# A change to a kernel

A Trainium2 kernel in raw Bass. Each change is traced through the code before it is run; then its result is given, and at the end why.

## The inputs

From the reference program:

~~~python
D_MODEL = 1024
BATCH = 1
SEQ = 256
DEPTH = 2
N_META = 16
LRU_WIDTH = D_MODEL
LRU_HEADS = 4
LRU_BLOCK = LRU_WIDTH // LRU_HEADS
LRU_C = 8.0
CONV_WIDTH = 4
GDN_HEADS = 8
GDN_HEAD_DIM = 128
GDN_WIDTH = GDN_HEADS * GDN_HEAD_DIM
GDN_CHUNK = 64
AB_SPLITS = (LRU_WIDTH, 2 * LRU_WIDTH, 2 * LRU_WIDTH + 3 * GDN_WIDTH,
             2 * LRU_WIDTH + 4 * GDN_WIDTH, 2 * LRU_WIDTH + 4 * GDN_WIDTH + GDN_HEADS)
AB_IN_COLS = 2 * LRU_WIDTH + 4 * GDN_WIDTH + 2 * GDN_HEADS
AB_MIX_WIDTH = LRU_WIDTH + GDN_WIDTH
S5_GROUP = 16
S5_STATE = 64
S5_GROUPS = D_MODEL // S5_GROUP
N_EXPERTS = 64
TOP_K = 8
N_GROUPS = 8
TOPK_GROUPS = 4
EXPERT_FF = 256
SHARED_FF = 256
ROUTED_SCALE = 2.5
ALPHA = (2.0 * DEPTH) ** 0.25
BETA = (8.0 * DEPTH) ** -0.25
N_EVEN = (DEPTH + 1) // 2
N_ODD = DEPTH // 2
LN_EPS = 1e-5
NORM_EPS = 1e-6
kernel_name = 'hybrid_rglru_gdn_s5_moe_deepnorm'
~~~

The reference program's inputs, by name, type and shape:

~~~text
x: float32 [1, 256, 1024]
meta_tokens: float32 [16, 1024]
ab_w_in: float32 [1, 1024, 6160]
ab_conv_w: float32 [1, 4, 1024]
ab_conv_b: float32 [1, 1024]
lru_w_r: float32 [1, 4, 256, 256]
lru_b_r: float32 [1, 1024]
lru_w_i: float32 [1, 4, 256, 256]
lru_b_i: float32 [1, 1024]
lru_lambda: float32 [1, 1024]
gdn_conv_w: float32 [1, 4, 3072]
gdn_a_log: float32 [1, 8]
gdn_dt_bias: float32 [1, 8]
gdn_norm_w: float32 [1, 128]
ab_w_out: float32 [1, 2048, 1024]
s5_lambda_re: float32 [1, 64, 64]
s5_lambda_im: float32 [1, 64, 64]
s5_log_dt: float32 [1, 64]
s5_b_re: float32 [1, 64, 64, 16]
s5_b_im: float32 [1, 64, 64, 16]
s5_c_re: float32 [1, 64, 16, 64]
s5_c_im: float32 [1, 64, 16, 64]
s5_d: float32 [1, 1024]
s5_w_out: float32 [1, 1024, 2048]
moe_w_router: float32 [2, 1024, 64]
moe_router_bias: float32 [2, 64]
moe_w_gate: float32 [2, 64, 1024, 256]
moe_w_up: float32 [2, 64, 1024, 256]
moe_w_down: float32 [2, 64, 256, 1024]
moe_shared_w_gate: float32 [2, 1024, 256]
moe_shared_w_up: float32 [2, 1024, 256]
moe_shared_w_down: float32 [2, 256, 1024]
ln_mix_g: float32 [2, 1024]
ln_mix_b: float32 [2, 1024]
ln_ffn_g: float32 [2, 1024]
ln_ffn_b: float32 [2, 1024]
~~~

## The kernel

This version passes the check below. Parts that the changes do not touch are left out, as marked.

~~~python
import math
from contextlib import ExitStack
import numpy as np
import concourse.bass as bass
from concourse import mybir
ALU = mybir.AluOpType
ACT = mybir.ActivationFunctionType
AX_X = mybir.AxisListType.X
F32 = mybir.dt.float32
I32 = mybir.dt.int32
U32 = mybir.dt.uint32
P = 128
# ... lines 13 to 15 left out
T = META + SEQ
DC = D // P
DEPTH = 2
# ... lines 19 to 36 left out
E = 64
# ... lines 38 to 41 left out
FF = 256
FC = FF // P
# ... lines 44 to 47 left out
GROUPS = 8
TOP_GROUPS = 4
# ... lines 50 to 73 left out
def times_loaded(layer, j, among=range(E)):
# ... lines 75 to 83 left out
def view(t, at, *dims):
    flat, names = t[:, at:at + math.prod(dims)], "abcd"[:len(dims)]
# ... lines 86 to 95 left out
class Chain:
    def __init__(self, eng, sem):
        self.eng, self.sem, self.n = eng, sem, 0
    def done(self, ins):
        ins.then_inc(self.sem, 1)
# ... lines 101 to 117 left out
    link(v.scalar_tensor_tensor(out=w, in0=w, scalar=2.0, in1=e, op0=ALU.mult, op1=ALU.mult))
# ... lines 119 to 124 left out
        link(v.scalar_tensor_tensor(out=out, in0=out, scalar=log1p_coef(k), in1=w2, op0=ALU.add, op1=ALU.mult))
def log1p_end(v, link, out, w):
    link(v.scalar_tensor_tensor(out=out, in0=out, scalar=1.0, in1=w, op0=ALU.add, op1=ALU.mult))
def in_projection(nc, k, ctx, mem):
# ... lines 129 to 134 left out
    hT, ring, ones = mem["hT"], mem["dense"], mem["ones"]
    with ExitStack() as inner:
        sem = inner.enter_context(Signals(nc))
# ... lines 138 to 152 left out
        loaded, h_loaded = sem("inproj_loaded"), [sem(f"h_pair{i}_loaded") for i in range(4)]
# ... lines 154 to 181 left out
        with nc.Block(no_gpsimd_drain=True) as block:
            @block.sync
            def _(sp):
# ... lines 185 to 196 left out
                for dst, name in ((conv_w, "conv_w"), (conv_b, "conv_b"), (w_bd, "w_bd")):
                    sp.dma_start(dst[:], k[name]).then_inc(loaded, 16)
# ... lines 199 to 207 left out
                for n in range(SLOTS_IN, N):
# ... lines 209 to 214 left out
                    if n == 32:
                        sp.wait_ge(kept, 16)
                        for i in range(8):
                            src = k["s5_cf_dram"].rearrange("b a x (g s) -> b g (a x) s", g=2)[i // 2, i % 2]
                            sp.dma_start(smem["s5_wide"][16 * i:16 * i + 16].rearrange("p a x s -> p (a x) s"),
                                         src.unsqueeze(0).broadcast_to([16, DC * 2 * STEP, STATES])).then_inc(spread, 16)
# ... lines 221 to 223 left out
            def _(pe):
                for n in range(N):
                    if n == 4:
                        pe.wait_ge(loaded, 48)
# ... lines 228 to 271 left out
            def _(act):
# ... lines 273 to 279 left out
                act.wait_ge(loaded, 48)
                act.wait_ge(mem["consts_loaded"], 16 * 11)
                for n in range(N + 2):
# ... lines 283 to 285 left out
                    if n < N:
                        m, src = IN_ORDER[n], ps[place(n) % 4][:, 0:T]
                        act.wait_ge(proj_done, place(n) + 1)
                        if n in conv_at:
# ... lines 290 to 294 left out
                            if m < 24:
                                act.activation(qkv[:, m, :], cin[:, cs % 4, 0:T], ACT.Identity,
                                               scale=conv_w[:, m, 0:1]).then_inc(started, 1)
                            else:
                                act.activation(xa[:, m - 32, :], cin[:, cs % 4, 0:T], ACT.Identity,
                                               scale=conv_w[:, m - 8, 0:1], bias=conv_b[:, m - 32:m - 31]).then_inc(started, 1)
# ... lines 301 to 312 left out
                    if n % 2 == 0 and 4 <= n < 36:
# ... lines 314 to 318 left out
                        act.activation(nrm[:, i % 2, :], sums[i % 2][:, 0:T], ACT.Sqrt, scale=float(P) if q else 1.0,
                                       bias=eps[:, q:q + 1]).then_inc(rooted, 1)
# ... lines 321 to 332 left out
                    if n == 7:
# ... lines 334 to 336 left out
                        act.activation(s1, s1, ACT.Exp, scale=-1.0).then_inc(decay_exp, 1)
                        step.done(act.activation(l8[:, 1, :], mem["lru_lam"][:], ACT.Abs))
                        act.activation(l8[:, 1, :], l8[:, 1, :], ACT.Exp, scale=-1.0).then_inc(decay_exp, 1)
# ... lines 340 to 359 left out
            def _(dve):
# ... lines 361 to 365 left out
                dve.wait_ge(loaded, 48)
                dve.wait_ge(mem["consts_loaded"], 16 * 11)
                hp, lam, link = mem["head_par"], mem["lru_lam"], step.done
                def head_decays(n):
# ... lines 370 to 379 left out
                    else:
                        for t0, w in CHUNKS:
                            ins = dve.tensor_tensor_scan(G[:, t0:t0 + w], s1[:, t0:t0 + w], s0[:, t0:t0 + w], 0.0,
                                                         ALU.mult, ALU.add)
                        ins.then_inc(decayed, 1)
# ... lines 385 to 417 left out
def group_mixers(nc, k, ctx, mem):
# ... lines 419 to 424 left out
    with ExitStack() as inner:
        sem = inner.enter_context(Signals(nc))
        sb = lambda name, shape: inner.enter_context(nc.sbuf_tensor(name, shape, F32))
# ... lines 428 to 434 left out
        X = view(upper, GATE_UP_5 - DC * P, 4, 4, HALF)
# ... lines 436 to 448 left out
        S = flat_values[:, 0:HEADS * P].rearrange("p (h d) -> p h d", h=HEADS)
# ... lines 450 to 452 left out
        c8, hT, norm_w = mem["c8"], mem["hT"], mem["norm_w"]
# ... lines 454 to 485 left out
        with nc.Block(no_gpsimd_drain=True) as block:
# ... lines 487 to 511 left out
            def _(pe):
# ... lines 513 to 667 left out
                def project(m, q):
# ... lines 669 to 677 left out
                    if q == 0 and m % 4 == 3:
                        pe.wait_ge(projected, m + 1)
                        pe.sem_inc(half_used[m // 4], 1)
# ... lines 681 to 730 left out
            def _(act):
                for i in range(16):
                    act.wait_ge(s_lg, i + 1)
                    act.activation(gates[:, i, :], bank[2 + i % 2][:, 0:T], ACT.Sigmoid,
                                   bias=mem["lru_b"][:, i:i + 1]).then_inc(s_gate, 1)
# ... lines 736 to 745 left out
                for c in range(DC):
                    act.wait_ge(s_u, c + 1)
                    act.activation(lru_t[:, c, :], gates[:, c, :], ACT.Tanh, scale=c8[:, c:c + 1]).then_inc(s_th, 1)
                act.wait_ge(s_th, DC)
                for c in range(DC):
                    act.activation(gates[:, c, :], gates[:, c, :], ACT.Exp, scale=c8[:, c:c + 1]).then_inc(s_th, 1)
# ... lines 752 to 761 left out
                def roots(i):
# ... lines 763 to 770 left out
                    act.activation(o_rt[0:n, cc, hs], o_sq[0:n, cc, hs], ACT.Sqrt, scale=1.0 / P,
                                   bias=mem["eps"][0:n, 0:1]).then_inc(s_rt, 1)
                for i, (lv, s) in enumerate(work):
# ... lines 774 to 786 left out
                    if i % 3 == 0 and 0 < i <= 3 * DC:
                        c = i // 3 - 1
                        act.wait_ge(s_m, c + 1)
                        act.activation(lru_t[:, c, :], lru_t[:, c, :], ACT.Sqrt, scale=-1.0).then_inc(s_sqrt, 1)
# ... lines 791 to 831 left out
            def _(dve):
# ... lines 833 to 901 left out
                def state_in(i):
# ... lines 903 to 909 left out
                    link(dve.tensor_tensor(sh, sh, egl[:, cc, 4 * half:4 * half + 4].unsqueeze(2).broadcast_to([P, 4, P]),
                                           ALU.mult))
                    dve.tensor_tensor(sh, sh, src, ALU.add).then_inc(s_sc, 1)
                for i, (lv, s) in enumerate(work):
# ... lines 914 to 916 left out
                    if lv == 0:
                        rows = slice(0, P) if s < 4 else slice(0, META)
                        idb = (ident2[:] if s < 4 else ident[rows, rows]).unsqueeze(1).broadcast_to([rows.stop, nh, w])
# ... lines 920 to 949 left out
                def rhs_in(i):
# ... lines 951 to 955 left out
                    link(dve.tensor_tensor(rr, bank[half][:].rearrange("p (h d) -> p h d", h=4),
                                           nbeg[:, cc, 4 * half:4 * half + 4].unsqueeze(2).broadcast_to([P, 4, P]),
# ... lines 958 to 960 left out
                def scale_rows(i):
# ... lines 962 to 968 left out
                    dve.tensor_tensor(o_rows[0:n, half].rearrange("p (h d) -> p h d", h=4),
                                      bank[out_bank(i)][0:n, :].rearrange("p (h d) -> p h d", h=4),
                                      rt.unsqueeze(2).broadcast_to([n, 4, P]), ALU.mult).then_inc(s_on, 1)
# ... lines 972 to 1012 left out
def expert_slot(mem, j):
# ... lines 1014 to 1019 left out
    return mem["gate_up_5"][:], dense[:, size:size + FC * D]
def gate_up_weights(mem, j):
    return expert_slot(mem, j)[0].rearrange("p (c n) -> p c n", c=DC)
def down_weights(mem, j):
    return expert_slot(mem, j)[1].rearrange("p (c n) -> p c n", c=FC)
# ... lines 1025 to 1030 left out
def load_down_half(sp, k, mem, layer, e, j, half):
    part = slice(half * BLOCK, (half + 1) * BLOCK)
    ready = (mem["down_low_ready"], mem["down_ready"])[half][SLOT_OF[j]]
    sp.dma_start(down_weights(mem, j)[:, :, part],
                 k["moe_down"][layer, e].rearrange("p (c n) -> p c n", c=FC)[:, :, part]).then_inc(ready, 16)
def load_down(sp, k, mem, layer, e, j):
    sp.dma_start(expert_slot(mem, j)[1], k["moe_down"][layer, e]).then_inc(mem["down_ready"][SLOT_OF[j]], 16)
EXPERT_CONSTS = ("sort_par", "unit_first", "spread_pos", "slot_id", "tok", "pair_base")
def load_router(sp, k, mem, layer):
    loaded = mem["router_loaded"]
    sp.dma_start(mem["router_w"][:], k["router_w"][layer]).then_inc(loaded, 16)
    sp.dma_start(mem["router_b"][:], k["router_b"][layer:layer + 1, :].broadcast_to([P, E])).then_inc(loaded, 16)
    sp.dma_start(mem["after"][:], k["after"]).then_inc(loaded, 16)
    sp.dma_start(mem["lower"][:], k["lower"]).then_inc(loaded, 16)
# ... lines 1045 to 1052 left out
def shared_weights(mem):
    ring = mem["dense"]
    return ring[:, 0], ring[:, 1].rearrange("p c n -> p (c n)")[:, 0:FC * D].rearrange("p (c n) -> p c n", c=FC)
# ... lines 1056 to 1060 left out
def load_first_experts(sp, k, mem, layer, js=range(FIXED)):
# ... lines 1062 to 1065 left out
def layer_norm(mem, sem, sb):
    hN, acc, ones, ln, eps = mem["hT"], mem["acc"], mem["ones"], mem["ln_par"], mem["eps"]
# ... lines 1068 to 1076 left out
    def scalar(act):
        for c in range(DC):
            act.wait_ge(centred, c + 1)
            act.activation(sq[:, c, :], hN[:, c, :], ACT.Square).then_inc(squared, 1)
        act.wait_ge(sq_summed, 1)
        act.activation(rstd[:], sqs[:, 0:T], ACT.Ln, scale=1.0 / D, bias=eps[:, 2:3]).then_inc(logged, 1)
        act.wait_ge(logged, 1)
        act.activation(rstd[:], rstd[:], ACT.Exp, scale=-0.5).then_inc(rooted, 1)
        for c in range(DC):
            gain, shift = (ln[:, (2 + i) * DC + c:(2 + i) * DC + c + 1] for i in range(2))
            act.wait_ge(scaled, c + 1)
            act.activation(hN[:, c, :], hN[:, c, :], ACT.Identity, scale=gain, bias=shift).then_inc(out, 1)
    def vector(dve):
        dve.tensor_scalar(mean[:], sums[:, 0:T], 1.0 / D, None, ALU.mult).then_inc(meaned, 1)
        dve.wait_ge(meaned, 1)
        for c in range(DC):
            dve.tensor_tensor(hN[:, c, :], acc[:, c, :], mean[:], ALU.subtract).then_inc(centred, 1)
        dve.wait_ge(rooted, 1)
        for c in range(DC):
            dve.tensor_tensor(hN[:, c, :], hN[:, c, :], rstd[:], ALU.mult).then_inc(scaled, 1)
# ... lines 1097 to 1099 left out
def expert_exchange(nc, mem, layer, held):
    W = T - first_token(layer)
    sem = held.enter_context(Signals(nc, f"x{layer}_"))
    sb = lambda name, shape, dt=F32: held.enter_context(nc.sbuf_tensor(f"x{layer}_{name}", shape, dt))
    ex = {"xg": sb("xg", [P, 2, D]), "selw": sb("selw", [P, AHEAD, P]), "gsb": sb("gsb", [P, 2, W]), "hit": sb("hit", [P, W]),
          "sg": sb("sg", [P, 4, W]), "idf": sb("idf", [P, 1]), "idx": sb("idx", [P, 4, 1], I32)}
    for name in ("xg_zero", "going", "unit_selected", "rows_broadcast", "gates_in", "scatter_ready", "index_summed",
                 "index_ready"):
        ex[name] = sem(name)
    ex["gathered"] = [sem("gathered_even"), sem("gathered_odd")]
    ex["sh_gu"], ex["sh_act"], ex["sh_mul"] = sem("sh_gate_up"), sem("sh_silu"), sem("sh_gated")
    if layer == DEPTH - 1:
# ... lines 1112 to 1118 stand in the diff
    for c in cs:
        mm = pe.matmul(bank[:, 0:W], w_gu[:, c, q * FF + m * P:q * FF + (m + 1) * P], hN[:, c, :],
                       start=(c == 0), stop=(c == DC - 1))
    if cs[-1] == DC - 1:
        mm.then_inc(ex["sh_gu"], 1)
def shared_silu(act, mem, ex, banks, m, W):
    act.wait_ge(ex["sh_gu"], m + 1)
    act.activation(mem["shared_act"][:, m, 0:W], banks[m][:, 0:W], ACT.Silu).then_inc(ex["sh_act"], 1)
def shared_gate(dve, mem, ex, banks, m, W):
    dve.wait_ge(ex["sh_act"], m + 1)
    dve.wait_ge(ex["sh_gu"], FC + m + 1)
    held = mem["shared_act"][:, m, 0:W]
    dve.tensor_tensor(held, held, banks[FC + m][:, 0:W], ALU.mult).then_inc(ex["sh_mul"], 1)
def is_wide(i):
    return int(len(UNITS[i]) == 4)
def select_unit(dve, mem, ex, i, shift):
    dve.tensor_scalar(ex["selw"][:, i % AHEAD, :], mem["spread_pos"][:, is_wide(i), :], shift, None,
                      ALU.is_equal).then_inc(ex["unit_selected"], 1)
def spread_unit(pe, mem, ex, i, banks, W):
    pe.wait_ge(ex["unit_selected"], i + 1)
    selw, pg = ex["selw"][:, i % AHEAD, :], mem["pg"]
    pe.matmul(banks[0][:, 0:W], selw[0:E], pg[0:E, 0:W], start=True, stop=True)
    pe.matmul(banks[1][:, 0:W], selw[E:], pg[E:, 0:W], start=True, stop=True).then_inc(ex["rows_broadcast"], 1)
def gates_in(act, ex, i, banks, W):
    act.wait_ge(ex["rows_broadcast"], i + 1)
    if i >= 2:
# ... lines 1145 to 1154 stand in the diff
                             op0=ALU.is_equal, op1=ALU.mult, accum_out=ex["idf"][:]).then_inc(ex["index_summed"], 1)
    dve.wait_ge(ex["index_summed"], i + 1)
    if i >= 4:
        dve.wait_ge(ex["gathered"][i % 2], 16 * ((i - 4) // 2 + 1))
    dve.tensor_scalar_add(ex["idx"][:, i % 4, :], ex["idf"][:], OUTSIDE).then_inc(ex["index_ready"], 1)
def gather(pool, mem, ex, i):
    pool.wait_ge(ex["index_ready"], i + 1)
    pool.sem_inc(ex["going"], 1)
# ... lines 1163 to 1166 left out
def norm_and_route(nc, k, mem, layer, ex):
    first, tiles = first_token(layer), token_tiles(layer)
    W, NT = T - first, len(tiles)
    hN, ident, pg, ones, ln, eps = mem["hT"][:, :, first:], mem["ident"], mem["pg"], mem["ones"], mem["ln_par"], mem["eps"]
    with ExitStack() as inner:
        sem = inner.enter_context(Signals(nc, f"r{layer}_"))
        sb = lambda name, shape, dt=F32: inner.enter_context(nc.sbuf_tensor(f"r{layer}_{name}", shape, dt))
        bank = mem["bank"]
        sums, sqs, lg_ps, bias_ps, sc_ps, rank_ps, both_ps = (bank[b] for b in (4, 5, 6, 7, 0, 5, 3))
        row_ps = [bank[b] for b in (1, 2, 3, 7, 1, 2)]
        sh_ps = [bank[b] for b in (6, 4, 5, 3)]
        spread_ps = ((bank[1], bank[2]), (bank[7], bank[0]))
        key_ps, sort_ps = bank[5], bank[3]
        sq, mean, rstd = mem["acc"][:, :, 0:W], sb("mean", [P, W]), sb("rstd", [P, W])
# ... lines 1181 to 1187 stand in the diff
        bi, mb, mr = (sb(n, [P, NT, E]) for n in ("bi", "mb", "mr"))
# ... lines 1189 to 1196 stand in the diff
        keys, above, at_rank = (sb(n, [E, E]) for n in ("keys", "above", "at_rank"))
        row, rank2 = sb("row", [1, E]), sb("rank2", [P, 1])
        sort = mem["sort_par"]
        key_off, number, ranks, twice, extras = (sort[:, a:b] for a, b in (
            (0, 1), (1, 2), (2, 2 + E), (2 + E, 2 + E + P), (2 + E + P, 2 + 2 * E + P)))
        ahead, warm = halves_ahead(layer), sb("warm", [1, 1])
        loaded, gu_ready = mem["router_loaded"], mem["shared_gate_up_ready"]
        meaned, centred, squared, sq_summed, sd_ready, rooted, scaled, out = (sem(n) for n in (
            "meaned", "centred", "squared", "sq_summed", "deviation", "rooted", "scaled", "normed"))
        weighed, biased, bias_in, logits, logit_in, scored = (sem(n) for n in (
            "weights_scaled", "bias_summed", "bias_in", "logits_summed", "logits_scaled", "scored"))
        score_turned, rows_t, rows_c, stored = sem("scores_turned"), sem("rows_turned"), sem("rows_copied"), mem["rows_stored"]
        step_s, selected, gated, ranked, masked, placed = (sem(n) for n in (
# ... lines 1210 to 1216 stand in the diff
            @block.sync
            def _(sp):
# ... lines 1219 to 1224 stand in the diff
            def _(pool):
                pool.memset(ex["xg"][:], 0.0).then_inc(ex["xg_zero"], 1)
                pool.wait_ge(loaded, 64 * (layer + 1))
                pool.tensor_tensor(wg[:], wr[:], ln[:, 4 * layer * DC:(4 * layer + 1) * DC].unsqueeze(2).broadcast_to(
                    [P, DC, E]), ALU.mult).then_inc(weighed, 1)
                for tt, (t0, n) in enumerate(tiles):
                    pool.wait_ge(rows_c, NT + tt + 1)
                    pool.dma_start(mem["rows_dram"][t0:t0 + n, :], row_tile(tt)[0:n]).then_inc(stored, 16)
                pool.wait_ge(stored, 16 * sum(len(token_tiles(la)) for la in range(layer + 1)))
# ... lines 1234 to 1253 stand in the diff
                mm.then_inc(score_turned, 1)
                def turn_rows(i):
                    half, tt = divmod(i, NT)
                    t0, n = tiles[tt]
                    pe.wait_ge(out, 4 * half + 4)
                    if i == 3:
                        pe.wait_ge(bias_in, 1)
                    elif i >= 4:
                        pe.wait_ge(rows_c, i - 3)
                    for c in range(4):
                        mm = pe.transpose(row_ps[i][0:n, c * P:(c + 1) * P], hN[:, 4 * half + c, t0:t0 + n], ident[:])
                    mm.then_inc(rows_t, 1)
                for i in range(2 * NT):
                    turn_rows(i)
                pe.wait_ge(selected, 1)
                for tt, (t0, n) in enumerate(tiles):
                    mm = pe.matmul(rank_ps[0:E, 0:W], sel[0:n, tt, :], after[0:n, tt, 0:W],
                                   start=(tt == 0), stop=(tt == NT - 1))
# ... lines 1272 to 1274 left out
                for tt, (t0, n) in enumerate(tiles):
                    mm = pe.transpose(both_ps[:, t0:t0 + n], sg2[0:n, tt].rearrange("p q e -> p (q e)"), ident[0:n, 0:n])
                mm.then_inc(ranked, 1)
                pe.wait_ge(placed, 2)
                pe.wait_ge(rows_c, 2 * NT)
                for i in range(2):
                    spread_unit(pe, mem, ex, i, spread_ps[i], W)
# ... lines 1282 to 1298 stand in the diff
                def normal(c):
                    act.wait_ge(scaled, c + 1)
                    act.activation(hN[:, c, :], hN[:, c, :], ACT.Identity, scale=gain(c), bias=shift(c)).then_inc(out, 1)
                for c in range(DC):
                    act.wait_ge(centred, c + 1)
                    act.activation(sq[:, c, :], hN[:, c, :], ACT.Square).then_inc(squared, 1)
# ... lines 1305 to 1318 stand in the diff
                    dst = row_tile(tt)[0:n].rearrange("p (r c q) -> p c q r", r=DC, c=DC)[:, 4 * half:4 * half + 4]
                    act.copy(dst, src).then_inc(rows_c, 1)
                act.wait_ge(ranked, 2)
                act.copy(maskT[:], both_ps[0:E, 0:W]).then_inc(masked, 1)
                act.copy(pg[E:, 0:W], both_ps[E:, 0:W]).then_inc(placed, 1)
                for i in range(2):
                    gates_in(act, ex, i, spread_ps[i], W)
                for m in range(min(ahead, FC)):
                    shared_silu(act, mem, ex, sh_ps, m, W)
            @block.vector
            def _(dve):
                step = Chain(dve, step_s)
                link = step.done
                dve.tensor_scalar(mean[:], sums[:, 0:W], 1.0 / D, None, ALU.mult).then_inc(meaned, 1)
                dve.wait_ge(meaned, 1)
# ... lines 1334 to 1348 stand in the diff
                link(dve.tensor_tensor(bi[:], sc, rb[:].unsqueeze(1).broadcast_to([P, NT, E]), ALU.add))
# ... lines 1350 to 1374 stand in the diff
                for tt in range(NT):
                    ins = dve.match_replace(out=mr[:, tt, :], in_to_replace=t8[:, tt, :], in_values=mb[:, tt, :],
                                            imm_value=-3e30)
                link(ins)
                dve.tensor_tensor(sel, mr[:], mb[:], ALU.not_equal).then_inc(selected, 1)
                dve.wait_ge(selected, 1)
                link(dve.tensor_tensor(gt, sc, sel, ALU.mult))
                link(dve.tensor_reduce(ws[:], gt, AX_X, ALU.add))
                link(dve.reciprocal(ws[:], ws[:]))
                link(dve.tensor_scalar(ws[:], ws[:], SCALE, None, ALU.mult))
                dve.tensor_tensor(gt, gt, ws[:].unsqueeze(2).broadcast_to([P, NT, E]), ALU.mult).then_inc(gated, 1)
# ... lines 1386 to 1390 left out
                dve.scalar_tensor_tensor(out=pg[0:E, 0:W], in0=rank_ps[0:E, 0:W], scalar=1.0, in1=maskT[:],
                                         op0=ALU.add, op1=ALU.mult).then_inc(placed, 1)
                dve.wait_ge(placed, 2)
                link(dve.tensor_reduce(cm[:], pg[0:E, 0:W], AX_X, ALU.max))
# ... lines 1395 to 1407 stand in the diff
                link(dve.tensor_copy(rank2[:], sort_ps[:, 2 * E:2 * E + 1]))
                dve.tensor_scalar(mem["unit_shift"][:], mem["unit_first"][:, 0:len(UNITS)], rank2[:, 0:1], None, ALU.add)
                link(dve.tensor_tensor(row[:], sort_ps[0:1, E:2 * E], extras[0:1], ALU.add))
                link(dve.tensor_reduce(rank2[0:1], row[:], AX_X, ALU.max))
                dve.tensor_copy(mem["count"][:], rank2[0:1]).then_inc(maxed, 1)
                dve.wait_ge(ex["rows_broadcast"], 2)
                link(dve.scalar_tensor_tensor(out=pg[0:E, 0:W], in0=maskT[:], scalar=extra[:, 0:1], in1=pg[0:E, 0:W],
                                              op0=ALU.mult, op1=ALU.add))
                for m in range(ahead - FC):
                    shared_gate(dve, mem, ex, sh_ps, m, W)
def experts(nc, k, mem, layer, ex, out=None):
    acc, ident, pg = mem["acc"], mem["ident"], mem["pg"]
    shift, xg, sg = mem["unit_shift"], ex["xg"], ex["sg"]
    gate_in, idf_ok, gathered = ex["gates_in"], ex["index_summed"], ex["gathered"]
    first, last, N = first_token(layer), layer == DEPTH - 1, len(UNITS)
    W = T - first
    PIECES = 2 * FC if last else DC
    total, out_rows = rows_of(mem["acc"], 2), rows_of(mem["hT"], 2)
    with ExitStack() as inner:
        sem = inner.enter_context(Signals(nc, f"e{layer}_"))
        sb = lambda name, shape, dt=F32: inner.enter_context(nc.sbuf_tensor(f"e{layer}_{name}", shape, dt))
# ... lines 1429 to 1432 left out
        sl, ac, aT, ys = sb("sl", [P, FF]), sb("ac", [P, FF]), sb("aT", [P, FC, P]), view(mem["route_consts"], 0, D)
        gu_ready, dn_ready = mem["gate_up_ready"], mem["down_ready"]
        sh_dn, sh_out = sem("sh_down"), sem("sh_out")
        hN, shared_act = mem["hT"][:, :, first:], mem["shared_act"][:, :, 0:W]
# ... lines 1437 to 1443 left out
        sh_ps, ahead = (None, bank[7], y0b, y1b), halves_ahead(layer)
# ... lines 1445 to 1453 left out
        with nc.Block(no_gpsimd_drain=not last) as block:
            @block.sync
            def _(sp):
                def experts_after(i):
# ... lines 1458 to 1477 left out
                    if i == SHARED_UNIT:
                        sp.wait_ge(ex["sh_gu"], 2 * FC)
# ... lines 1480 to 1498 left out
            def _(pe):
# ... lines 1500 to 1513 left out
                def gate_up(i):
                    n = P // len(UNITS[i])
                    for j in UNITS[i]:
                        if j in IN_HALVES:
                            pe.wait_ge(mem["gate_up_low_ready"][SLOT_OF[j]], times_loaded(layer, j, IN_HALVES))
                        else:
                            pe.wait_ge(gu_ready[SLOT_OF[j]], times_loaded(layer, j))
# ... lines 1521 to 1524 left out
                    for c in range(DC):
                        for j in UNITS[i] if c == DC // 2 else ():
                            if j in IN_HALVES:
                                pe.wait_ge(gu_ready[SLOT_OF[j]], times_loaded(layer, j))
# ... lines 1529 to 1554 left out
                def turn_act(i):
# ... lines 1556 to 1558 left out
                    for f in range(FC):
                        mm = pe.transpose(atb[:, f * P:(f + 1) * P], ac[:, f * P:(f + 1) * P], ident[:])
                    mm.then_inc(at, 1)
                def down(i):
# ... lines 1563 to 1571 left out
                    for h, yb in enumerate((y0b, y1b)):
# ... lines 1573 to 1575 left out
                        for f in range(FC):
                            for e, j in enumerate(UNITS[i]):
                                mm = pe.matmul(yb[e * n:(e + 1) * n, :], aT[:, f, e * n:(e + 1) * n],
                                               down_weights(mem, j)[:, f, h * BLOCK:(h + 1) * BLOCK],
                                               start=(f == 0), stop=(f == FC - 1))
                        mm.then_inc((dn_low, dn)[h], 1)
                def shared_down():
                    pe.wait_ge(mem["shared_down_ready"], 16 * (layer + 1))
                    for m in range(PIECES):
# ... lines 1585 to 1587 left out
                        for c in range(FC):
                            if last:
                                mm = pe.matmul(cb[m % 2][:], shared_act[:, c, tokens], sh_down_w[:, c, columns],
                                               start=(c == 0), stop=(c == FC - 1))
                            else:
                                mm = pe.matmul(cb[m % 2][:, 0:W], sh_down_w[:, c, m * P:(m + 1) * P], shared_act[:, c, :],
                                               start=(c == 0), stop=(c == FC - 1))
# ... lines 1595 to 1599 left out
                for i in range(N):
# ... lines 1601 to 1606 left out
                    if i == SHARED_UNIT + 1:
                        pe.wait_ge(ex["sh_mul"], FC)
# ... lines 1609 to 1629 left out
            def _(act):
# ... lines 1631 to 1638 left out
                for i in range(N):
# ... lines 1640 to 1650 left out
                    act.copy(aT[:], atb[:, 0:FF].rearrange("p (f n) -> p f n", f=FC)).then_inc(ate, 1)
# ... lines 1652 to 1661 left out
            def _(dve):
                def select(i):
                    dve.wait_ge(ex["rows_broadcast"], i - AHEAD + 1)
# ... lines 1665 to 1735 left out
def final_norm(k, mem, sem, out, total, out_rows, parts, xg, xgT, addd, done):
# ... lines 1737 to 1740 left out
    table_held, affine_in, centre, spread, rooted, scaled, ready, stored = (sem(n) for n in (
        "root_held", "final_affine_in", "row_means", "row_squares", "row_deviations", "rows_centred", "rows_ready", "out_stored"))
    def loads(sp, gu, n):
        sp.wait_ge(gu, n)
        sp.dma_start(affine, k["ln_out"].unsqueeze(0).broadcast_to([P, 2, D])).then_inc(affine_in, 16)
# ... lines 1746 to 1752 left out
    def hold_root(act):
        act.activation(std[0:1, 0:1], mem["eps"][0:1, 0:1], ACT.Sqrt).then_inc(table_held, 1)
    def scalar(act):
        act.wait_ge(table_held, 1)
        for tile in range(2):
# ... lines 1758 to 1761 left out
            act.activation(std[:, tile:tile + 1], var[:, tile:tile + 1], ACT.Sqrt, scale=1.0 / D,
                           bias=mem["eps"][:, 2:3]).then_inc(rooted, 1)
# ... lines 1764 to 1786 left out
def more_rounds(k, mem, layer, sem, main, PIECES, piece, buf):
    acc, ident, pg, base, slot_id, tok = (mem[n] for n in ("acc", "ident", "pg", "pair_base", "slot_id", "tok"))
# ... lines 1789 to 1791 left out
    W, last = T - first_token(layer), layer == DEPTH - 1
    gu_ready, dn_ready, passed = sem("round_gate_up_ready"), sem("round_down_ready"), sem("round_passed")
# ... lines 1794 to 1801 left out
    def over_items(eng, longest, item, new_round=None, at_end=None):
        with eng.If(longest > SLOTS):
            eng.wait_ge(main[0], main[1])
            with eng.Fori(1, (longest + (SLOTS - 1)) // SLOTS) as r:
                if new_round:
                    new_round(r)
                with eng.Fori(0, PAIRS) as p:
# ... lines 1809 to 1811 left out
                    eng.sem_inc(passed, 1)
            if at_end:
                at_end()
    def sync(sp, longest):
        def item(p, n):
            for e in range(2):
                w_gate_up, w_down = expert_slot(mem, e)
                sp.dma_start(w_gate_up, k["moe_gate_up"][layer, p * 2 + e]).then_inc(gu_ready, 16)
                sp.dma_start(w_down, k["moe_down"][layer, p * 2 + e]).then_inc(dn_ready, 16)
        over_items(sp, longest, item)
    def pool(pool, longest):
        def item(p, n):
            pool.wait_ge(indexed, n)
            pool.sem_inc(going, 1)
# ... lines 1826 to 1830 left out
    def tensor(pe, longest, summed):
        def item(p, n):
# ... lines 1833 to 1843 left out
            pe.wait_ge(gu_ready, n * 32)
# ... lines 1845 to 1880 left out
    def scalar(act, longest, at_end=None):
        def item(p, n):
# ... lines 1883 to 1889 left out
            act.copy(aT[:], atb[:, 0:FF].rearrange("p (f n) -> p f n", f=FC)).then_inc(ate, 1)
# ... lines 1891 to 1893 left out
    def vector(dve, longest, total, parts):
        def new_round(r):
            dve.tensor_scalar_add(pg[0:E, 0:W], pg[0:E, 0:W], -float(SLOTS)).then_inc(round_set, 1)
            dve.tensor_copy(basew[:], base[:]).then_inc(round_set, 1)
            dve.wait_ge(round_set, r * 2)
            dve.sem_inc(passed, 1)
        def item(p, n):
            dve.tensor_scalar(selw[:, 0, :], basew[:], 0.0, None, ALU.is_equal).then_inc(picked, 1)
            dve.wait_ge(gate_in, n)
            dve.tensor_scalar_add(basew[:], basew[:], -2.0).then_inc(placed, 1)
            dve.scalar_tensor_tensor(out=sg[:, 0, :], in0=t0b[:, 0:W], scalar=slot_id[:, 0:1], in1=gsb[:, 0],
                                     op0=ALU.is_equal, op1=ALU.mult).then_inc(placed, 1)
            dve.scalar_tensor_tensor(out=hit[:], in0=t0b[:, 0:W], scalar=slot_id[:, 0:1], in1=tok[:, 0:W],
                                     op0=ALU.is_equal, op1=ALU.mult, accum_out=idf[:]).then_inc(placed, 1)
# ... lines 1908 to 1924 left out
        def sums_again():
            for m in range(PIECES):
                _, tile, _, columns = piece(m)
                dve.tensor_reduce(parts[:, m:m + 1], total[:, tile, columns], AX_X, ALU.add).then_inc(resummed, 1)
# ... lines 1929 to 1945 left out
    link(dve.scalar_tensor_tensor(out=r, in0=ku, scalar=-C1, in1=th, op0=ALU.mult, op1=ALU.add))
    link(dve.scalar_tensor_tensor(out=r, in0=ku, scalar=-C2, in1=r, op0=ALU.mult, op1=ALU.add))
    link(dve.scalar_tensor_tensor(out=r, in0=ku, scalar=-C3, in1=r, op0=ALU.mult, op1=ALU.add))
# ... lines 1949 to 1969 left out
def s5_sines(act, act_sem, phase_sem, mem):
# ... lines 1971 to 1977 left out
    act.activation(par[:, 6, :], par[:, 3, :], ACT.Sin, scale=0.5).then_inc(act_sem, 1)
# ... lines 1979 to 1986 left out
def s5_powers(pool, link, mem, done):
# ... lines 1988 to 1996 left out
    for i in range(1, STEP):
        ins = s5_product(pool, link, mem, c(i), c(0), a(i - 1))
        if i < STEP - 1:
            link(ins)
    ins.then_inc(done, 1)
    link(pool.tensor_tensor(rho[:], coef[:, 0, :], coef[:, 0, :], ALU.mult))
    link(pool.tensor_tensor(rho[:], rho[:], rho[:], ALU.mult))
def s5_output_weights(pool, link, k, mem):
    J = S5_TILES
# ... lines 2006 to 2008 left out
    each = lambda x: x.unsqueeze(2).broadcast_to([P, J, 16])
# ... lines 2010 to 2030 left out
def s5_input_weights(pool, link, k, mem):
    wide, br, fed, stored = mem["s5_wide"], mem["s5_br"], mem["s5_fed"], mem["fed_stored"]
# ... lines 2033 to 2044 left out
def spread_s5_inputs(sp, k, mem):
    wide = k["s5_wb_dram"].rearrange("p l q a m -> p (l q a) m")
    narrow = k["s5_fed_dram"].rearrange("p l q a s -> p (l q a) s")
    for i in range(8):
        rows, g = slice(16 * i, 16 * i + 16), i % 2
        sp.dma_start(wide[rows, :, STATES * g:STATES * (g + 1)], narrow[rows]).then_inc(mem["wb_stored"], 16)
        sp.dma_start(wide[rows, :, STATES * (1 - g):STATES * (2 - g)],
                     k["s5_zeros"].unsqueeze(1).broadcast_to([16, 2 * STEP * DC, STATES])).then_inc(mem["wb_stored"], 16)
# ... lines 2053 to 2084 left out
def s5_buffers(ctx, nc, mem):
    sb = lambda name, shape: ctx.enter_context(nc.sbuf_tensor(f"s5_{name}", shape, F32))
    J = S5_TILES
# ... lines 2088 to 2103 left out
    half = S5_TILES // 2
# ... lines 2105 to 2134 left out
def s5_skip_terms(pool, mem):
    s5 = mem["s5"]
    pool.memset(s5["rho"][:, :, 0], 0.0).then_inc(s5["rho_ready"], 1)
    pool.tensor_copy(s5["rho"][:, :, 1:], mem["s5_rho"][:].unsqueeze(2).broadcast_to([P, S5_TILES, STEPS - 1])).then_inc(
        s5["rho_ready"], 1)
    pool.wait_ge(s5["d_loaded"], 32)
    pool.tensor_tensor(s5["skip"][:], s5["eye"][:].unsqueeze(1).broadcast_to([P, DC, QUAD]),
                       mem["s5_d"][:].unsqueeze(2).broadcast_to([P, DC, QUAD]), ALU.mult).then_inc(s5["skip_ready"], 1)
def s5_mixer(nc, k, mem, ex, buffers):
    hT, ring = mem["hT"], mem["dense"]
    with ExitStack() as outer:
        first = first_token(DEPTH - 1)
        W, FS = T - first, first // STEP
        hN = hT[:, :, first:]
# ... lines 2149 to 2152 left out
        with ExitStack() as inner:
            sem = inner.enter_context(Signals(nc, "s5_"))
            sb = lambda name, shape, dt=F32: inner.enter_context(nc.sbuf_tensor(f"s5_{name}", shape, dt))
# ... lines 2156 to 2169 left out
            flat = lambda v: v.rearrange("p b n -> p (b n)")
# ... lines 2171 to 2344 left out
def trunk(nc, k, out, phases=4):
    with ExitStack() as ctx:
        sb = lambda name, shape, dt=F32: ctx.enter_context(nc.sbuf_tensor(name, shape, dt))
        sem = lambda name: ctx.enter_context(nc.semaphore(name))
        mem = {
            "hT": sb("hT", [P, DC, T]), "dense": sb("dense_ring", [P, 2, DC, BLOCK]),
            "ident": sb("ident", [P, P]), "ones": sb("ones", [P, P]), "eps": sb("eps", [P, 3]),
            "ln_par": sb("ln_par", [P, 8 * DC]), "s5_d": sb("s5_d", [P, DC]),
            "s5_rho": sb("s5_rho", [P, S5_TILES]),
            "consts_loaded": sem("consts_loaded"), "rows_stored": sem("rows_stored"), "expert_consts": sem("expert_consts_loaded"),
# ... lines 2355 to 2398 left out
        ex = ctx.enter_context(ExitStack())
# ... lines 2400 to 2426 left out
    ex = np.arange(E)
# ... lines 2428 to 2438 left out
        "after": (t[None, None, :] > tile_tok[:, :, None]).astype(f),
# ... lines 2440 to 2474 left out
    for layer in range(DEPTH):
# ... lines 2476 to 2522 left out
~~~

## The check

Each version is built for the chip and then run in the instruction-level simulator with its race detector on. The run must end, and the outputs must be finite and agree with the reference within bounds. A version can fail by a data race, a semaphore race, a deadlock, NaN or inf, wrong values, a read of memory that it has not written, or a refusal by the build. The simulator fills memory that was never written with NaN and refuses most reads of bytes that still belong to an earlier tile.

## Change 1, to the kernel above

~~~diff
--- before.py
+++ after.py
@@ -1112,7 +1112,7 @@
         mem["gate_up_5"] = sb("gate_up_5", [P, GATE_UP])
     return ex
 def halves_ahead(layer):
-    return 1 if layer == DEPTH - 1 else FC
+    return 1
 def shared_half(pe, mem, ex, hN, bank, j, cs=range(DC)):
     q, m = divmod(j, FC)
     W, w_gu = hN.shape[-1], shared_weights(mem)[0]
@@ -1145,10 +1145,16 @@
         act.wait_ge(ex["scatter_ready"], i - 1)
     act.copy(ex["gsb"][:, i % 2], banks[1][:, 0:W]).then_inc(ex["gates_in"], 1)
 def place_unit(dve, mem, ex, i, banks, W):
+    scatter_unit(dve, mem, ex, i, banks, W)
+    locate_unit(dve, mem, ex, i, banks, W)
+def scatter_unit(dve, mem, ex, i, banks, W):
     dve.wait_ge(ex["gates_in"], i + 1)
     mine = mem["slot_id"][:, is_wide(i):is_wide(i) + 1]
     dve.scalar_tensor_tensor(out=ex["sg"][:, i % 4, :], in0=banks[0][:, 0:W], scalar=mine, in1=ex["gsb"][:, i % 2],
                              op0=ALU.is_equal, op1=ALU.mult).then_inc(ex["scatter_ready"], 1)
+def locate_unit(dve, mem, ex, i, banks, W):
+    dve.wait_ge(ex["rows_broadcast"], i + 1)
+    mine = mem["slot_id"][:, is_wide(i):is_wide(i) + 1]
     if i > 0:
         dve.wait_ge(ex["index_ready"], i)
     dve.scalar_tensor_tensor(out=ex["hit"][:], in0=banks[0][:, 0:W], scalar=mine, in1=mem["tok"][:, 0:W],
@@ -1181,7 +1187,7 @@
         rows = rows_of(mem["acc"], 2)
         tail = sb("rows_tail", [META, D]) if NT > 2 else None
         row_tile = lambda tt: rows[:, tt, :] if tt < 2 else tail[:]
-        wr, rb, after, lower = (mem[n] for n in ("router_w", "router_b", "after", "lower"))
+        wr, rb, after = (mem[n] for n in ("router_w", "router_b", "after"))
         wg = sb("wg", [P, DC, E]) if layer == DEPTH - 1 else view(mem["gate_up_5"], 0, DC, E)
         lgT = sb("logits", [E, W]) if layer == DEPTH - 1 else mem["gate_up_5"][0:E, DC * E:DC * E + W]
         bias = sb("logit_bias", [E, 1])
@@ -1189,8 +1195,7 @@
         sg2 = sb("sel_gates", [P, NT, 2, E])
         sel, gt = sg2[:, :, 0, :], sg2[:, :, 1, :]
         m8 = sb("m8", [P, NT * GROUPS, 8])
-        gs, rk, gm = (sb(n, [P, NT, GROUPS]) for n in ("gs", "rk", "gm"))
-        cmp, eq = sb("cmp", [P, NT * GROUPS, GROUPS]), sb("eq", [P, NT * GROUPS, GROUPS])
+        gs, g8, gm = (sb(n, [P, NT, GROUPS]) for n in ("gs", "g8", "gm"))
         t8, ws = sb("t8", [P, NT, 8]), sb("ws", [P, NT])
         maskT = sb("maskT", [E, W])
         cm, key, rank, extra = (sb(n, [E, 1]) for n in ("cm", "key", "rank", "extra"))
@@ -1210,7 +1215,7 @@
             "step", "selected", "gated", "ranked", "mask_in", "placed"))
         keyed, spread, placed_by, sorted_, maxed = (sem(n) for n in (
             "keys_ready", "keys_spread", "ranks_ready", "sorted", "count_ready"))
-        warmed, ordered = sem("table_held"), sem("order_ready")
+        warmed, ordered, asked = sem("table_held"), sem("order_ready"), sem("gather_asked")
         gain = lambda c: ln[:, 4 * layer * DC + c:4 * layer * DC + c + 1]
         shift = lambda c: ln[:, (4 * layer + 1) * DC + c:(4 * layer + 1) * DC + c + 1]
         with nc.Block(no_gpsimd_drain=True) as block:
@@ -1219,6 +1224,7 @@
                 if layer > 0:
                     load_shared_gate_up(sp, k, mem, layer)
                 load_shared_down(sp, k, mem, layer)
+                sp.wait_ge(asked, 1)
                 sp.wait_ge(ordered, 1)
                 load_expert(sp, k, mem, layer, FIXED)
             @block.gpsimd
@@ -1234,20 +1240,20 @@
                 pool.wait_ge(ex["xg_zero"], 1)
                 for i in range(2):
                     gather(pool, mem, ex, i)
+                    pool.sem_inc(asked, 1)
             @block.tensor
             def _(pe):
+                pe.wait_ge(loaded, 64 * (layer + 1))
+                for c in range(DC):
+                    mm = pe.matmul(bias_ps[0:E, 0:1], wr[:, c, :], shift(c), start=(c == 0), stop=(c == DC - 1))
+                mm.then_inc(biased, 1)
                 for c in range(DC):
                     pe.wait_ge(squared, c + 1)
                     mm = pe.matmul(sqs[:, 0:W], ones[:], sq[:, c, :], start=(c == 0), stop=(c == DC - 1))
                 mm.then_inc(sq_summed, 1)
                 pe.wait_ge(weighed, 1)
                 for c in range(DC):
-                    mm = pe.matmul(lg_ps[0:E, 0:W], wg[:, c, :], hN[:, c, :], start=(c == 0), stop=(c == DC - 1))
-                mm.then_inc(logits, 1)
-                pe.wait_ge(loaded, 64 * (layer + 1))
-                for c in range(DC):
-                    mm = pe.matmul(bias_ps[0:E, 0:1], wr[:, c, :], shift(c), start=(c == 0), stop=(c == DC - 1))
-                mm.then_inc(biased, 1)
+                    pe.matmul(lg_ps[0:E, 0:W], wg[:, c, :], hN[:, c, :], start=(c == 0), stop=(c == DC - 1)).then_inc(logits, 1)
                 pe.wait_ge(scored, 1)
                 for tt, (t0, n) in enumerate(tiles):
                     mm = pe.transpose(sc_ps[0:n, tt * E:(tt + 1) * E], lgT[:, t0:t0 + n], ident[0:E, 0:E])
@@ -1282,17 +1288,13 @@
                 pe.wait_ge(mem["expert_consts"], 16 * len(EXPERT_CONSTS))
                 pe.wait_ge(keyed, 1)
                 pe.matmul(key_ps[0:E, 0:E], ones[0:E, 0:E], keys[:], start=True, stop=True).then_inc(spread, 1)
-                pe.wait_ge(gu_ready, 32 * (layer + 1))
-                shared_half(pe, mem, ex, hN, sh_ps[0], 0, range(0, 4))
                 pe.wait_ge(masked, 1)
                 pe.wait_ge(placed_by, 2)
                 pe.matmul(sort_ps[:, 2 * E:2 * E + 1], twice, rank[:], start=True, stop=True)
                 pe.matmul(sort_ps[0:1, 0:E], number, at_rank[:], start=True, stop=True)
                 pe.matmul(sort_ps[0:1, E:2 * E], cm[:], at_rank[:], start=True, stop=True).then_inc(sorted_, 1)
-                shared_half(pe, mem, ex, hN, sh_ps[0], 0, range(4, DC))
-                for j in range(1, ahead):
-                    if j == 3:
-                        pe.wait_ge(maxed, 1)
+                pe.wait_ge(gu_ready, 32 * (layer + 1))
+                for j in range(ahead):
                     shared_half(pe, mem, ex, hN, sh_ps[j], j)
             @block.scalar
             def _(act):
@@ -1305,14 +1307,15 @@
                 act.wait_ge(sq_summed, 1)
                 act.activation(rstd[:], sqs[:, 0:W], ACT.Sqrt, scale=1.0 / D, bias=eps[:, 2:3]).then_inc(sd_ready, 1)
                 act.activation(warm[:], eps[0:1, 0:1], ACT.Sigmoid).then_inc(warmed, 1)
+                for c in range(3):
+                    normal(c)
                 act.wait_ge(logit_in, 1)
                 act.wait_ge(bias_in, 1)
                 act.activation(lgT[:], lgT[:], ACT.Sigmoid, bias=bias[:, 0:1]).then_inc(scored, 1)
+                for c in range(3, DC):
+                    normal(c)
                 for i in range(2 * NT):
                     half, tt = divmod(i, NT)
-                    if tt == 0:
-                        for c in range(4 * half, 4 * half + 4):
-                            normal(c)
                     n = tiles[tt][1]
                     act.wait_ge(rows_t, i + 1)
                     src = row_ps[i][0:n, :].rearrange("p (c q r) -> p c q r", c=4, r=DC)
@@ -1334,15 +1337,18 @@
                 for c in range(DC):
                     dve.tensor_tensor(hN[:, c, :], hN[:, c, :], mean[:], ALU.subtract).then_inc(centred, 1)
                 def scale(c):
+                    dve.wait_ge(logits, c + 1)
                     dve.tensor_tensor(hN[:, c, :], hN[:, c, :], rstd[:], ALU.mult).then_inc(scaled, 1)
+                dve.wait_ge(biased, 1)
+                dve.tensor_copy(bias[:], bias_ps[0:E, 0:1]).then_inc(bias_in, 1)
                 dve.wait_ge(sd_ready, 1)
                 dve.reciprocal(rstd[:], rstd[:]).then_inc(rooted, 1)
                 dve.wait_ge(rooted, 1)
-                dve.wait_ge(logits, 1)
+                for c in range(0, 4):
+                    scale(c)
+                dve.wait_ge(logits, DC)
                 dve.tensor_tensor(lgT[:], lg_ps[0:E, 0:W], rstd[0:E], ALU.mult).then_inc(logit_in, 1)
-                dve.wait_ge(biased, 1)
-                dve.tensor_copy(bias[:], bias_ps[0:E, 0:1]).then_inc(bias_in, 1)
-                for c in range(0, 4):
+                for c in range(4, DC):
                     scale(c)
                 dve.wait_ge(score_turned, 1)
                 sc = sc_ps[:, 0:NT * E].rearrange("p (t e) -> p t e", t=NT)
@@ -1350,25 +1356,22 @@
                 for i in range(NT * GROUPS):
                     ins = dve.max(out=m8[:, i, :], in_=bi[:, i // GROUPS, (i % GROUPS) * 8:(i % GROUPS + 1) * 8])
                 link(ins)
-                for c in range(4, DC):
-                    scale(c)
                 gsf = gs[:].rearrange("p t g -> p (t g)")
                 link(dve.tensor_tensor(gsf, m8[:, :, 0], m8[:, :, 1], ALU.add))
-                a = gs[:].unsqueeze(2).broadcast_to([P, NT, GROUPS, GROUPS])
-                b = gs[:].unsqueeze(3).broadcast_to([P, NT, GROUPS, GROUPS])
-                each = lambda t: t[:].rearrange("p (t i) j -> p t i j", t=NT)
-                dve.tensor_tensor(each(cmp), a, b, ALU.is_gt)
-                link(dve.tensor_tensor(each(eq), a, b, ALU.is_equal))
-                link(dve.tensor_tensor(each(eq), each(eq), lower[:].unsqueeze(1).broadcast_to([P, NT, GROUPS, GROUPS]),
-                                       ALU.mult))
-                link(dve.tensor_tensor(cmp[:], cmp[:], eq[:], ALU.add))
-                link(dve.tensor_reduce(rk[:].rearrange("p t g -> p (t g)"), cmp[:], AX_X, ALU.add))
-                link(dve.tensor_scalar(gm[:], rk[:], float(TOP_GROUPS), None, ALU.is_lt))
-                link(dve.tensor_scalar(rk[:], gm[:], 1e30, -1e30, ALU.mult, ALU.add))
-                wide = lambda t: t[:].rearrange("p t g -> p (t g)").unsqueeze(2).broadcast_to([P, NT * GROUPS, 8])
+                for tt in range(NT):
+                    ins = dve.max(out=g8[:, tt, :], in_=gs[:, tt, :])
+                link(ins)
+                link(dve.memset(g8[:, :, TOP_GROUPS:], 3e30))
+                for tt in range(NT):
+                    ins = dve.match_replace(out=gm[:, tt, :], in_to_replace=g8[:, tt, :], in_values=gs[:, tt, :],
+                                            imm_value=-3e30)
+                link(ins)
+                link(dve.tensor_tensor(gm[:], gm[:], gs[:], ALU.is_equal))
                 flat = lambda t: t[:].rearrange("p t (g i) -> p (t g) i", i=8)
-                link(dve.tensor_tensor(flat(mb), flat(bi), wide(gm), ALU.mult))
-                link(dve.tensor_tensor(flat(mb), flat(mb), wide(rk), ALU.add))
+                link(dve.scalar_tensor_tensor(out=flat(mb),
+                                              in0=gm[:].rearrange("p t g -> p (t g)").unsqueeze(2).broadcast_to(
+                                                  [P, NT * GROUPS, 8]),
+                                              scalar=-2e30, in1=flat(bi), op0=ALU.mult, op1=ALU.add))
                 for tt in range(NT):
                     ins = dve.max(out=t8[:, tt, :], in_=mb[:, tt, :])
                 link(ins)
@@ -1395,13 +1398,15 @@
                 link(dve.scalar_tensor_tensor(out=key[:], in0=cm[:], scalar=float(E), in1=key_off, op0=ALU.mult,
                                               op1=ALU.add))
                 dve.tensor_scalar(keys[:], ident[0:E, 0:E], key[:, 0:1], None, ALU.mult).then_inc(keyed, 1)
-                place_unit(dve, mem, ex, 0, spread_ps[0], W)
+                locate_unit(dve, mem, ex, 0, spread_ps[0], W)
                 dve.wait_ge(spread, 1)
                 dve.scalar_tensor_tensor(out=above[:], in0=key_ps[0:E, 0:E], scalar=key[:, 0:1], in1=ones[0:E, 0:E],
                                          op0=ALU.is_gt, op1=ALU.mult, accum_out=rank[:]).then_inc(placed_by, 1)
                 dve.wait_ge(placed_by, 1)
                 dve.tensor_scalar(at_rank[:], ranks, rank[:, 0:1], None, ALU.is_equal).then_inc(placed_by, 1)
-                place_unit(dve, mem, ex, 1, spread_ps[1], W)
+                locate_unit(dve, mem, ex, 1, spread_ps[1], W)
+                for i in range(2):
+                    scatter_unit(dve, mem, ex, i, spread_ps[i], W)
                 link(dve.tensor_scalar(extra[:], rank[:], PAIR_RANKS - 0.5, float(SLOTS // 2), ALU.is_gt, ALU.mult))
                 dve.wait_ge(sorted_, 1)
                 dve.tensor_copy(mem["order"][:], sort_ps[0:1, 0:E]).then_inc(ordered, 1)
~~~

### Trace

1. The hunks in order.
   - `halves_ahead` returns 1 for both layers (layer 0 had FC = 2).
   - `place_unit` splits into `scatter_unit` (sg, gsb, `scatter_ready`) and `locate_unit` (hit, idf, idx), the latter with a new `rows_broadcast` wait.
   - `lower`, `rk`, `cmp` and `eq` go; `g8` comes, [P, NT, 8].
   - Semaphore `asked` is new: two pool increments, one sync wait.
   - PE: the bias matmuls (bank 7) move first, and `logits` counts 8. The shared half (bank 6) follows the sort matmuls (bank 3).
   - ACT: normals 0..2 come before the sigmoid and 3..7 after it.
   - DVE: the bias copy is early, and `scale(c)` waits `logits` c+1.
   - Group choice uses max, memset and match_replace.
   - Units 0 and 1 are located first and scattered later.

2. Bias first on PE. `pe.wait_ge(loaded, 64 * (layer + 1))` covers `router_w`; the pool uses the same wait before reading `wr` and `ln`. The output is bank 7, sqs is bank 5 and lg is bank 6, so the three groups share no bank. DVE waits `biased` 1, then copies bank 7 while PE may write banks 5 or 6. Bank 7 is written next by `row_ps[3]`, and `turn_rows(3)` waits `bias_in` 1. That overlap closes.

3. Can `scale(c)` overwrite hN[c] before the logits matmul reads it? Trip c=0: DVE waits `logits` 1, which rides on matmul 0. Trip c=3 waits 4, and trip c=7 waits 8. The Trainium skill's TensorE page says matmuls start and complete in program order, so each count covers the matmul that reads that chunk. Matmul c reads chunk c only. Square's read of the same chunk lies behind `squared`, `sq_summed`, `sd_ready`, `rooted`. The normal for c waits `scaled` c+1. Every in-place write on hN is ordered.

4. Is there a cycle among the engines? PE: loaded, squared, weighed, logits to 8, none of which needs `scaled`. DVE: biased, sd_ready, rooted, scales 0..3 (logits 1..4), logits 8, `logit_in`, scales 4..7, then `score_turned`. ACT: normals 0..2 need scaled 3, given before `logit_in`; then the sigmoid gives `scored`; normals 3..7 need scaled 8, given with no wait on ACT after `sd_ready`. PE waits `scored`, then `turn_rows(0)` waits `out` 4, from normal(3) after the sigmoid. The second half waits `out` 8, also before ACT's row copies. No loop forms.

5. lgT: DVE reads bank 6 after `logits` 8, and ACT waits both `logit_in` and `bias_in` before using lgT and bias. The later shared half writes bank 6 after PE has passed `scored`, which follows DVE's read. Closed.

6. Group choice. `g8[:, tt]` receives the eight group sums in descending order; the input width 8 matches the existing max calls on width 8. Entries 4..7 then become 3e30, with `link` on both sides. `match_replace` replaces the four top sums in gs by -3e30; 3e30 matches nothing, as sums are near sigmoid size. `gm == gs` gives 0 for chosen groups and 1 for the rest. Is the polarity right? mb = gm * -2e30 + bi: chosen groups keep bi exactly, others are about -2e30. Eight experts are taken from 4 * 8 = 32 candidates, so no -2e30 value enters t8. In the next replacement -3e30 differs from every mb, so `not_equal` stays right. Ties go to whichever occurrence match_replace takes; exact ties of group sums are not expected. No 0 * inf arises, since all constants are below 3.4e38.

7. Rows 16..127 of the third tile in layer 0: bi already covered all P rows of sc_ps, and the old code carried the same values through max and match_replace. Does the new form add a read? g8, gm and gs are written over all P and every tt before being read; g8's eight columns come from max before the memset overwrites four. No unwritten byte is added.

8. `locate_unit(0)`: previously `gates_in` 1 implied `rows_broadcast` 1; the latter is now waited on directly. DVE reads bank 1 while ACT may read bank 2; for unit 1 it is bank 7 against bank 0. The PSUM page of the Trainium skill makes even read against read in one bank and quadrant a collision, but these banks differ. PE at this time writes 5, 3 and 6, and may still write 7 and 0 for unit 1 while DVE reads bank 1. For i=1, `index_ready` 1 protects idf and hit. Are `tok` and `slot_id` loaded? `rows_broadcast` follows `unit_selected`, whose instruction reads `spread_pos`. The DVE wait on those constants lies in left-out lines, before reads that already existed.

9. Scatters 0 and 1 wait `gates_in` 1 and 2, and write sg slots 0 and 1. ACT's `gates_in` for units 0 and 1 waits on no scatter, so the late scatter cannot block it. Experts still call `place_unit`, with the same order within. The later `pg` rewrite still waits `rows_broadcast` 2, so PE's reads of pg are finished.

10. `asked`: the pool increments 1 and 2 in program order, and sync waits for 1. `gather(0)` needs `index_ready` 1 and earlier stores; DVE reaches it through `placed`, with nothing from sync's later load. `ordered` comes from DVE after `sorted_`. Does PE's sort need sync? It waits `masked` and `placed_by` only. The shared gate-up load that PE awaits afterwards was issued before `asked`. Sync cannot stall the loop. One engine makes both increments, so no two sources compete to meet the wait.

11. Sort on PE: at bank 3, both_ps was read by ACT; `masked` 1 and the earlier `placed` 2 cover both copies. at_rank comes with `placed_by` 2. The removed `maxed` wait guarded j=3, whose output is bank 3; `range(ahead)` is now only j=0, so nothing writes bank 3 after the sort.

12. `halves_ahead(0)` = 1: the norm block gives half 0 and silu 0, `sh_gu` 1. `range(ahead - FC)` is empty, as with 2. `experts` has `sh_ps = (None, bank[7], y0b, y1b)`, with an entry for index 1, and layer 1 already runs with ahead = 1. W = 272 fits 512 columns. Those loops are left out; the printed lines use `ahead` generically.

13. Space: `cmp`, `eq` and `rk` leave while only the equally small `g8` arrives, so SBUF use falls. `lower` is still loaded, so `loaded` still reaches 64 per layer. `wide` and `rk` have no remaining printed use.

14. Forecast: no fault found. The riskiest new access is the in-place scaling of hN[c] between logits matmuls, closed by `dve.wait_ge(logits, c + 1)`. The remaining doubt is layer 0's shared half 1 in bank 7 inside left-out lines.

Verdict before the run: it passes the check (chance of passing: 86 in 100).

### Result

The version passed the check.

## Why change 1 passed

A near version failed with a data race:

~~~text
RaceCondition: Single-core race (core 0)
WRITE(hT) without proper synchronization with prior op READ(hT) which is PE instruction #1439, but this WRITE is only synchronized with PE instructions through #1438.
Prior Instruction I-4181 :  PE Matmult wait:S[r0_weights_scaled]>=1 out=[dt.float32@banks_set+3072:[[4096, 64], [1, 272]]] in=[dt.float32@hT_set:[[2176, 128], [1, 272]], dt.float32@upper_set+24576:[[28672, 128], [1, 64]]] start_tensor_calc=True stop_tensor_calc=False tile_size=(128, 64) tile_position=(0, 0) 
[cut]
~~~

From that version to this one:

~~~diff
--- before.py
+++ after.py
@@ -1254,6 +1254,5 @@
                 pe.wait_ge(weighed, 1)
                 for c in range(DC):
-                    mm = pe.matmul(lg_ps[0:E, 0:W], wg[:, c, :], hN[:, c, :], start=(c == 0), stop=(c == DC - 1))
-                mm.then_inc(logits, 1)
+                    pe.matmul(lg_ps[0:E, 0:W], wg[:, c, :], hN[:, c, :], start=(c == 0), stop=(c == DC - 1)).then_inc(logits, 1)
                 pe.wait_ge(scored, 1)
                 for tt, (t0, n) in enumerate(tiles):
@@ -1339,4 +1338,5 @@
                     dve.tensor_tensor(hN[:, c, :], hN[:, c, :], mean[:], ALU.subtract).then_inc(centred, 1)
                 def scale(c):
+                    dve.wait_ge(logits, c + 1)
                     dve.tensor_tensor(hN[:, c, :], hN[:, c, :], rstd[:], ALU.mult).then_inc(scaled, 1)
                 dve.wait_ge(biased, 1)
@@ -1347,5 +1347,5 @@
                 for c in range(0, 4):
                     scale(c)
-                dve.wait_ge(logits, 1)
+                dve.wait_ge(logits, DC)
                 dve.tensor_tensor(lgT[:], lg_ps[0:E, 0:W], rstd[0:E], ALU.mult).then_inc(logit_in, 1)
                 for c in range(4, DC):
~~~

The change lets DVE scale `hN[:, c, :]` in place while PE is still forming the logits from the unscaled chunks. Two lines keep this right: each logits matmul carries `.then_inc(logits, 1)`, and `scale(c)` begins with `dve.wait_ge(logits, c + 1)`. Matmul c reads chunk c only, and the Trainium skill's TensorE page states that matmuls start and complete in program order, so count c + 1 covers that read. `dve.wait_ge(logits, DC)` then guards the read of `lg_ps`.

The near version had one increment after the last matmul and no wait in `scale`. Its first four scales stood before `dve.wait_ge(logits, 1)`, behind only `meaned`, `biased`, `sd_ready` and `rooted` in this block, none of which covers a logits matmul. The message names a WRITE(hT) against the READ(hT) of PE instruction #1439, with PE synchronized only through #1438. The printed prior instruction waits `r0_weights_scaled`>=1 and has start set and stop clear, so it is the first logits matmul, c = 0. The writer is not printed; it is likely `scale(0)`. PE through #1438 is likely the last square-sum matmul, reached through `sq_summed`, `sd_ready` and `rooted`. The deciding rule, that a write needs proper synchronization with another engine's earlier read of the same chunk (here a wait), comes from the message.

On a chip. No chip run of this version is shown, and a pass in the simulator leaves that open.

The trace in hindsight. The forecast was right. Step 3 decided it: the matmul's read of chunk c is covered by `logits` c+1. Step 7 is right in "g8, gm and gs are written over all P": `dve.max`, `match_replace` and `tensor_tensor` write them; how the rows of `sc_ps` behind `bi` are filled is only partly printed. Step 10 is false in "It waits `masked` and `placed_by` only": PE also passes `expert_consts` and `keyed` before the sort; the printed sync lines still show no loop. Step 8 (constants loaded) and step 12 (layer 0's shared half 1) rested on left-out lines; the pass settles both for the simulator.

To carry over. When an in-place write moves ahead of the end of a matmul loop that reads the same buffer, check that the write to chunk c waits for an increment on the matmul that reads chunk c or on a later one; here each matmul increments `logits` and the write waits for c + 1.
